# A change to a kernel

A Trainium2 kernel in Tile. Each change is traced through the code before it is run; then its result is given, and at the end why.

## The inputs

From the reference program:

~~~python
D_MODEL = 1024
BATCH = 1
SEQ = 512
DEPTH = 2
MIX_WIDTH = D_MODEL
S5_WIDTH = MIX_WIDTH // 2
S5_GROUP_DIM = 16
S5_GROUPS = S5_WIDTH // S5_GROUP_DIM
S5_STATE = 64
S5_DT_MIN = 1e-3
S5_DT_MAX = 1e-1
HG_WIDTH = MIX_WIDTH - S5_WIDTH
HG_HEADS = 4
HG_HEAD_DIM = HG_WIDTH // HG_HEADS
GLA_HEADS = 4
GLA_KEY_WIDTH = D_MODEL // 2
GLA_VALUE_WIDTH = D_MODEL
GLA_DK = GLA_KEY_WIDTH // GLA_HEADS
GLA_DV = GLA_VALUE_WIDTH // GLA_HEADS
GLA_GATE_RANK = 16
GLA_GATE_NORM = 16.0
CHUNK = 64
FFN_HIDDEN = -(-8 * D_MODEL // (3 * 256)) * 256
N_EVEN = (DEPTH + 1) // 2
N_ODD = DEPTH // 2
EVEN_IN = S5_WIDTH + 4 * HG_WIDTH
ODD_IN = 2 * GLA_KEY_WIDTH + 2 * GLA_VALUE_WIDTH
N_MOD = 6
EPS = 1e-6
kernel_name = "hybrid_s5_hgrn2_gla_adaln_block"
~~~

The reference program's inputs, by name, type and shape:

~~~text
x: float32 [1, 512, 1024]
c: float32 [1, 1024]
ada_w: float32 [2, 1024, 6144]
ada_b: float32 [2, 6144]
norm_mix_g: float32 [2, 1024]
norm_ffn_g: float32 [2, 1024]
ev_w_in: float32 [1, 1024, 2560]
ev_w_out: float32 [1, 1024, 1024]
s5_lam_re: float32 [1, 32, 64]
s5_lam_im: float32 [1, 32, 64]
s5_b_re: float32 [1, 32, 64, 16]
s5_b_im: float32 [1, 32, 64, 16]
s5_c_re: float32 [1, 32, 16, 64]
s5_c_im: float32 [1, 32, 16, 64]
s5_d: float32 [1, 512]
s5_log_step: float32 [1, 32]
s5_w_glu: float32 [1, 512, 512]
s5_b_glu: float32 [1, 512]
hg_lb_logits: float32 [3, 512]
hg_norm_g: float32 [1, 128]
od_w_in: float32 [1, 1024, 3072]
od_w_a1: float32 [1, 1024, 16]
od_w_a2: float32 [1, 16, 512]
od_b_a: float32 [1, 512]
gla_norm_g: float32 [1, 256]
od_w_out: float32 [1, 1024, 1024]
ffn_w1: float32 [2, 1024, 2816]
ffn_w3: float32 [2, 1024, 2816]
ffn_w2: float32 [2, 2816, 1024]
final_norm_g: float32 [1024]
~~~

## The kernel

This version passes the check below. Parts that the changes do not touch are left out, as marked.

~~~python
import math
from contextlib import ExitStack, nullcontext
import concourse.bass as bass
import concourse.tile as tile
from concourse import mybir
from concourse._compat import with_exitstack
F32 = mybir.dt.float32
F32R = mybir.dt.float32r
U32 = mybir.dt.uint32
U8 = mybir.dt.uint8
I32 = mybir.dt.int32
AF = mybir.ActivationFunctionType
ALU = mybir.AluOpType
AX = mybir.AxisListType
P = 128
D = 1024
T = 512
KT = D // P
NB = T // P
HID = 2816
S5W = 512
EPS = 1e-6
SLOTS = {"n": 4, "X": 4, "sc": 2, "r": 8, "s": 16, "t": 13}
TABLES = {
# ... lines 25 to 28 left out
TH = (slice(0, T // 2), slice(T // 2, T))
LEVELS = (1, 2, 4, 8, 16, 32, 64)
MAGIC = 12582912.0
TWO_PI = 6.2831850051879883
# ... lines 33 to 44 left out
):
# ... lines 46 to 48 left out
    cp = ctx.enter_context(tc.tile_pool(name="cp", bufs=1))
    wp = ctx.enter_context(tc.tile_pool(name="wp", bufs=3))
    xp = ctx.enter_context(tc.tile_pool(name="xp", bufs=1))
    hp = ctx.enter_context(tc.tile_pool(name="hp", bufs=2))
    tp = ctx.enter_context(tc.tile_pool(name="tp", bufs=1))
    ap = ctx.enter_context(tc.tile_pool(name="ap", bufs=2))
    sp = ctx.enter_context(tc.tile_pool(name="sp", bufs=4))
    pm = ctx.enter_context(tc.tile_pool(name="pm", bufs=4, space=bass.MemoryType.PSUM))
    pa = ctx.enter_context(tc.tile_pool(name="pa", bufs=2, space=bass.MemoryType.PSUM))
    def tt(name, tag, shape=(P, T), dtype=F32):
        return tp.tile(list(shape), dtype, tag=tag, name=name, bufs=SLOTS[tag])
    def sm(name, shape, dtype=F32, bufs=4):
        return sp.tile(list(shape), dtype, name=name, tag=name, bufs=bufs)
    def const(name, shape, dtype=F32):
        return cp.tile(list(shape), dtype, name=name, tag=name)
    def mm_ps(name, shape=(P, T)):
        return pm.tile(list(shape), F32, tag="mm", name=name)
    def ps_a(name, shape=(P, T)):
        return pa.tile(list(shape), F32, tag="a", name=name)
    def ps_b(name, shape=(P, T)):
        return pa.tile(list(shape), F32, tag="b", name=name)
    V, A, G, PE = nc.vector, nc.scalar, nc.gpsimd, nc.tensor
    def act(o, i, f, **kw):
        return A.activation(out=o, in_=i, func=f, **kw)
    table = {"set": None, "last": None}
    order = mybir.DependencyInfo(mybir.DependencyClass.NoSync, mybir.DependencyReason.DATA)
    def tact(o, i, f, **kw):
        def queue(new):
            if table["last"] is not None:
                tc.add_manual_dep(new.ins, table["last"].ins.name, order, reason="table sets in order")
            table["last"] = new
        if table["set"] != TABLES[f]:
            table["set"] = TABLES[f]
            queue(A.preload_act_table_set(TABLES[f]))
        ins = act(o, i, f, **kw)
        queue(ins)
        return ins
    def ttv(e, o, a, b, op):
        e.tensor_tensor(out=o, in0=a, in1=b, op=op)
    def tsv(e, o, a, s1, op0, s2=None, op1=None):
        if s2 is None:
            e.tensor_scalar(out=o, in0=a, scalar1=s1, scalar2=None, op0=op0)
        else:
            e.tensor_scalar(out=o, in0=a, scalar1=s1, scalar2=s2, op0=op0, op1=op1)
    def stt(o, a, s, b, op0, op1):
        V.scalar_tensor_tensor(out=o, in0=a, scalar=s, in1=b, op0=op0, op1=op1)
# ... lines 95 to 100 left out
    xin = hp.tile([P, NB, D], F32, tag="h", name="xin", bufs=2)
# ... lines 102 to 140 left out
    V.tensor_copy(out=cols2, in_=tps[:, 0:32])
# ... lines 142 to 144 left out
    V.tensor_copy(out=cols1, in_=tps[:, 0:P])
    def ada_loads():
        for l, pieces in later:
            n = 2 * len(pieces)
            r = P // n
            src = ada_w[l].rearrange("(k z r) n -> k r z n", z=2, r=r)
            for k in range(4 * n):
                wr = wp.tile([P, 2, T], F32, tag="ar", name=f"ar{l}{pieces[0]}{k}", bufs=2)
                for g in range(n):
                    c0 = pieces[g // 2] * D + g % 2 * T
                    nc.sync.dma_start(out=wr[g * r : g * r + r], in_=src[k, :, :, c0 : c0 + T])
                for j in range(2):
                    yield wr[:, j, :]
    def ada_run():
        loads = ada_loads()
        nxt = [next(loads) for _ in range(2)]
        for l, pieces in later:
            n = 2 * len(pieces)
            acc = ap.tile([P, T], F32, tag="acc", name=f"acc{l}{pieces[0]}", bufs=1)
# ... lines 164 to 189 left out
    def ada_steps():
        n, upto = pace
        for _ in range(n):
            if len(done) < 2 + upto:
                next(ada, None)
    def ada_need(*ps):
        while not done.issuperset(ps):
            next(ada)
    pace = [0, 0]
    xT = [xp.tile([P, T], F32, name=f"x{m}", tag=f"x{m}") for m in range(KT)]
    def wraw(src, nk, name, cols=P):
        raw = wp.tile([P, nk, cols], F32, tag="raw", name=f"raw_{name}", bufs=3)
        nc.sync.dma_start(out=raw, in_=src.rearrange("(k p) n -> p k n", p=P))
        return raw
    def wsplit(raw, nk, name, cols=P, e=nc.vector):
        hi = wp.tile([P, nk, cols], F32R, tag="whi", name=f"whi_{name}", bufs=3)
        act(hi, raw, AF.Copy)
        lo = wp.tile([P, nk, cols], F32R, tag="wlo", name=f"wlo_{name}", bufs=3)
        ttv(e, lo, raw, hi.bitcast(F32), ALU.subtract)
        return hi, lo
    def wload(src, nk, name, cols=P):
        w = wsplit(wraw(src, nk, name, cols), nk, name, cols)
        ada_steps()
        return w
    def split(e, src, name, th, tl):
        hi = tt(f"hi_{name}", th, dtype=F32R)
        lo = tt(f"lo_{name}", tl, dtype=F32R)
        act(hi, src, AF.Copy)
        ttv(e, lo, src, hi.bitcast(F32), ALU.subtract)
        return hi, lo
    def blocks(w, cols=slice(0, P)):
        return [tuple(z[:, k, cols] for z in w) for k in range(w[0].shape[1])]
    def proj(ps, ws, acts, ts=slice(0, T), ks=None):
        n = len(ws)
        for i, ((hi, lo), (ah, al)) in enumerate(zip(ws, acts, strict=True)):
            if ks and i not in ks:
                continue
            PE.matmul(ps, lhsT=hi, rhs=ah[:, ts], start=(i == 0), stop=False)
            PE.matmul(ps, lhsT=hi, rhs=al[:, ts], start=False, stop=False)
            ins = PE.matmul(ps, lhsT=lo, rhs=ah[:, ts], start=False, stop=(i == n - 1))
        return ins
    def proj_halves(todo, acts):
        for ts in TH:
            for ps, ws in todo:
                proj(ps[:, ts], ws, acts, ts)
    def proj_tok(src, acts, name):
        half = KT // 2
        ws = [wload(src[i * half * P : (i + 1) * half * P, :], half, f"{name}{i}", 2 * P) for i in range(2)]
        res = []
        for b0 in range(0, NB, 2):
            ps = mm_ps(f"{name}{b0}", (P, 2, 2 * P))
            for i in range(2):
                o = ps[:, i, :]
                s = slice((b0 + i) * P, (b0 + i + 1) * P)
                for k in range(KT):
# ... lines 245 to 248 left out
                    PE.matmul(o, lhsT=al[:, s], rhs=hi, start=False, stop=(k == KT - 1))
            res.append(ps)
        return res
    eps = const("eps", [P, 1])
    G.memset(eps, EPS)
    def inv_rms(name, ss, n, table=True):
        rs, t, v = (sm(f"{name}{i}", ss.shape) for i in ("rs", "nt", "nv"))
        if table:
            tact(rs, ss, AF.Sqrt, scale=1.0 / n, bias=eps)
        tsv(V, v, ss, 1.0 / n, ALU.mult, EPS, ALU.add)
        if table:
# ... lines 260 to 268 left out
    def norm_stats(name, z):
        ts, nb, pst, tag = TH[z], NB // 2, (ps_a, ps_b)[z], "nX"[z]
        sums = tt(f"na_{name}", tag, (P, 2, T // 2))
        for m in range(KT):
            sq = sums[:, m] if m < 2 else tt(f"nsq_{name}{m}", tag, (P, T // 2))
            act(sq, xT[m][:, ts], AF.Square)
            if 1 < m < KT - 1:
                i = int(m not in (2, 4))
                ttv(V if i and not z else G, sums[:, i], sums[:, i], sq, ALU.add)
        parts = [sums[:, 0], sums[:, 1], sq]
        ps = pst(f"nst_{name}", (P, nb + 1, P))
        rb, st = ps[:, 0:nb, :], ps[:, nb, 0:nb]
        for i, q in enumerate(parts):
            for b in range(nb):
                PE.matmul(st, lhsT=q[:, b * P : (b + 1) * P], rhs=eb[:, b, 0:nb],
# ... lines 284 to 286 left out
        for b in range(nb):
            tsv(V, dg[:, b, :], ident, rs[:, b : b + 1], ALU.mult)
            PE.matmul(rb[:, b, :], lhsT=ones, rhs=dg[:, b, :], start=True, stop=True)
        return rb.rearrange("p b t -> p (b t)")
    def norm_parts(name):
        hh = hp.tile([P, KT, T], F32R, tag="h", name=f"hhi_{name}", bufs=2)
        hl = hp.tile([P, KT, T], F32R, tag="h", name=f"hlo_{name}", bufs=2)
        return [(hh[:, m, :], hl[:, m, :]) for m in range(KT)]
    def norm_out(xn, parts, q, l, base, m):
        hh, hl = parts[m]
        gain, shift = gsc[:, q, m : m + 1], mod[:, l, base + m : base + m + 1]
        act(hh, xn, AF.Identity, scale=gain, bias=shift)
        t = tt(f"ht{l}{m}", "t")
        stt(t, xn, gain, hh.bitcast(F32), ALU.mult, ALU.subtract)
        tsv(V, hl, t, shift, ALU.add)
    def norm_mod(q, l, base, name, parts, z):
        ada_need((l, base // 8), (l, base // 8 + 1))
        rb = norm_stats(f"{name}{z}", z)
        ts = TH[z]
        for m in range(KT):
            hh, hl = (i[:, ts] for i in parts[m])
            shift = mod[:, l, base + m : base + m + 1]
            hf = tt(f"hf_{name}{z}{m}", "nX"[z], (P, T // 2))
            stt(hf, rb, gsc[:, q, m : m + 1], xT[m][:, ts], ALU.mult, ALU.mult)
            act(hh, hf, AF.Identity, bias=shift)
            stt(hl, hf, shift, hh.bitcast(F32), ALU.add, ALU.subtract)
    def ada_first_loads(half):
        tags = iter("s" * 15 + "n")
        ws = []
        for k in range(KT):
            for i in (1, 0):
                w = tt(f"ar0{i}{half}{k}", next(tags))
                nc.sync.dma_start(out=w, in_=ada_w[0, k * P : (k + 1) * P, i * D + half * T : i * D + half * T + T])
                ws.append(w)
        return ws
    def after(ins):
        return tc.issue_after(ins.ins) if ins is not None else nullcontext()
    def ada_first(half, ws, rows=(), fold=lambda: None):
# ... lines 325 to 338 left out
        rsb = tt(f"rsb{half}", "sc")[0:1, :]
        act(rsb, row, AF.Copy)
        with after(last if KT in rows else None):
            for m in range(4):
                PE.matmul(fp[:, m : m + 1], lhsT=acc[:, m * P : (m + 1) * P], rhs=ones[:, 0:1], start=True, stop=True)
            for m in range(4):
                ins = PE.matmul(fp[:, 4 + m : 5 + m], lhsT=rsb[:, m * P : (m + 1) * P], rhs=ones[0:1, 0:1],
                                start=True, stop=True)
        for i in range(2):
            c0 = i * 8 + half * 4
# ... lines 349 to 352 left out
        return ins, gsc_
    def residual(ps, m, l, i, ts=slice(0, T)):
        ada_need((l, i))
        gate = mod[:, l, 8 * i + m : 8 * i + m + 1]
        stt(xT[m][:, ts], ps, gate, xT[m][:, ts], ALU.mult, ALU.add)
    msk = const("msk", [P, len(LEVELS) * 64], U8)
    cidx = tt("cidx", "X", (P, P))
    nc.scalar.dma_start(out=cidx, in_=cst[:, P + 2 : 2 * P + 2])
    mrow = tt("mrow", "X", (P, len(LEVELS) * 64))
    nc.scalar.dma_start(out=mrow, in_=lmask)
    V.tensor_copy(out=msk, in_=mrow)
    def core(os, name, Q, K, cum, gs, vw, dv, tag, pst, nw):
        sc = tt(f"sc_{name}", "sc", (P, NB, P))
        ps = pst(f"dgp_{name}", (P, NB, P))
        for w in range(NB):
            s = slice(w * P, (w + 1) * P)
            PE.matmul(ps[:, w, :], lhsT=K[:, s], rhs=Q[:, s], start=True, stop=True)
        ttv(V, sc, ps, ident.unsqueeze(1).to_broadcast([P, NB, P]), ALU.mult)
        for li, b in enumerate(LEVELS):
            n = T // (2 * b)
            X = tt(f"X_{name}{b}", "X")
            xv, cv, qv, kv = (z.rearrange("p (n b) -> p n b", b=2 * b) for z in (X, cum, Q, K))
            tot = cv[:, :, b - 1 : b].to_broadcast([P, n, b])
            tact(xv[:, :, b:], cv[:, :, b:], AF.Exp, scale=gs)
            if b > 1:
                ttv(G, xv[:, :, :b], tot, cv[:, :, :b], ALU.subtract)
                tact(xv[:, :, :b], xv[:, :, :b], AF.Exp, scale=gs)
                ttv(V, xv[:, :, :b], xv[:, :, :b], kv[:, :, :b], ALU.mult)
            ttv(V, xv[:, :, b:], xv[:, :, b:], qv[:, :, b:], ALU.mult)
# ... lines 382 to 384 left out
            for w in range(NB):
                PE.matmul(
                    ps[:, w, :].rearrange("p (n b) -> p n b", b=b),
                    lhsT=(X if b > 1 else K)[:, w * P : (w + 1) * P],
                    rhs=xv[:, w * nb : (w + 1) * nb, b:], start=True, stop=True,
                )
            V.copy_predicated(
# ... lines 392 to 397 left out
        e0 = tt(f"e0_{name}", tag)
        tact(e0, cum, AF.Exp, scale=gs)
        el = sm("el", [P, NB])
        V.tensor_copy(out=el, in_=e0[:, P - 1 : T : P])
        ttv(G, e0, e0, Q, ALU.mult)
        kh = tt(f"kh_{name}", "X", (P, 3, P))
        c3 = cum[:, 0 : 3 * P].rearrange("p (w t) -> p w t", t=P)
        ttv(G, kh, c3[:, :, P - 1 : P].to_broadcast([P, 3, P]), c3, ALU.subtract)
        tact(kh, kh, AF.Exp, scale=gs)
        ttv(G, kh, kh, K[:, 0 : 3 * P].rearrange("p (w t) -> p w t", t=P), ALU.mult)
        yield
        ps = pst(f"kht_{name}", (P, 3, P))
        for w in range(3):
            PE.transpose(ps[:, w, :], kh[:, w, :], ident)
        kt = tt(f"kT_{name}", "X", (P, 3, P))
        act(kt, ps, AF.Copy)
        st = [None]
        for w in range(3):
            ps = pst(f"st_{name}{w}", (P, dv))
            PE.matmul(ps, lhsT=kt[:, w, :], rhs=vw(w), start=True, stop=True)
            if w * dv % (2 * P) == 0:
                S2 = sm("S", [P, 2 * P])
            S = S2[:, w * dv % (2 * P) :][:, 0:dv]
            if w == 0:
                V.tensor_copy(out=S, in_=ps)
            else:
                stt(S, st[w], el[:, w : w + 1], ps, ALU.mult, ALU.add)
            st.append(S)
        yield
        for w0 in range(0, NB, nw):
            po = pst(f"o_{name}{w0}", (P, nw, dv))
            for w in range(w0, w0 + nw):
                o = po[:, w - w0, :]
                PE.matmul(o, lhsT=sc[:, w, :], rhs=vw(w), start=True, stop=(w == 0))
                if w:
                    PE.matmul(o, lhsT=e0[:, w * P : (w + 1) * P], rhs=st[w], start=False, stop=True)
            os.append((po, range(w0, w0 + nw)))
    def in_step(*runs):
        runs = list(runs)
        while runs:
            runs = [r for r in runs if next(r, runs) is not runs]
    def head_out(name, os, gate, dv, rtag, pst, table):
        res = [tuple(tt(f"{i}_y_{name}{v}", rtag, dtype=F32R) for i in ("hi", "lo")) for v in range(dv // P)]
        def run():
            for po, ws in os:
                n = len(ws)
                ts = slice(ws[0] * P, (ws[-1] + 1) * P)
                ss = sm("ss", [P, n])
                y = tt(f"y_{name}{ws[0]}", "X", (P, n, dv))
                for i in range(n):
                    act(y[:, i, :], po[:, i, :], AF.Square, accum_out=ss[:, i : i + 1])
                rs = inv_rms("h", ss, dv, table)
                for i, w in enumerate(ws):
                    stt(y[:, i, :], po[:, i, :], rs[:, i : i + 1], gate(w), ALU.mult, ALU.mult)
                for v, (hi, lo) in enumerate(res):
                    ps = pst(f"yT_{name}{v}{ws[0]}", (P, n * P))
                    for i in range(n):
                        PE.transpose(ps[:, i * P : (i + 1) * P], y[:, i, v * P : (v + 1) * P], ident)
                    act(hi[:, ts], ps, AF.Copy)
                    ttv(V, lo[:, ts], ps, hi[:, ts].bitcast(F32), ALU.subtract)
                yield
        return res, run()
    def lower_bounds():
        lbm = const("lbm", [P, 12, 4])
        lg_ = [cols2[:, 16 + 4 * i : 20 + 4 * i] for i in range(3)]
        z = [lbm[:, i, :] for i in range(8)]
        ttv(V, z[0], lg_[0], lg_[1], ALU.max)
        ttv(V, z[0], z[0], lg_[2], ALU.max)
        for i in range(3):
            ttv(V, z[1 + i], lg_[i], z[0], ALU.subtract)
            tact(z[1 + i], z[1 + i], AF.Exp)
        ttv(V, z[4], z[1], z[2], ALU.add)
        ttv(V, z[4], z[4], z[3], ALU.add)
        V.reciprocal(out=z[4], in_=z[4])
# ... lines 472 to 476 left out
    def s5_params():
        A_, B_ = prow[:, 2, :], prow[:, 3, :]
        tact(lsrow, lsrow, AF.Exp)
        db = lsrow.unsqueeze(2).to_broadcast([16, 2, 64])
        for i in range(2):
            ttv(G, prow[:, 2 + i, :].rearrange("j (g p) -> j g p", g=2),
                prow[:, i, :].rearrange("j (g p) -> j g p", g=2), db, ALU.mult)
        ps = ps_b("pps")
        for i in range(4):
            PE.transpose(ps[:, i * 16 : (i + 1) * 16], prow[:, i, :], ident[0:16, 0:16])
        PE.transpose(ps[0:32, 64:80], drow, ident[0:16, 0:16])
        pc = const("pc", [P, 80])
        V.tensor_copy(out=pc[:, 0:64], in_=ps[:, 0:64])
        V.tensor_copy(out=pc[0:32, 64:80], in_=ps[0:32, 64:80])
        lr, li, a, b = (pc[:, i * 16 : (i + 1) * 16] for i in range(4))
        s = const("s5s", [P, 24, 16])
        n, r, sh, ch, sb, cm, ea, p, em, m, e1r, e1i, t0, t1, den, cr, ci, fr, rho, fh, fl, t2 = (s[:, i, :] for i in range(22))
        tact(ea, a, AF.Exp)
        tact(rho, a, AF.Exp, scale=4.0)
        lbs.append(lower_bounds())
        tsv(G, n, b, 1.0 / (2 * math.pi), ALU.mult, MAGIC, ALU.add)
        tsv(G, n, n, MAGIC, ALU.subtract)
        tsv(G, t0, n, PI2_A, ALU.mult)
        ttv(G, r, b, t0, ALU.subtract)
        tsv(G, t0, n, PI2_B, ALU.mult)
        ttv(G, r, r, t0, ALU.subtract)
        tsv(G, t0, n, PI2_C, ALU.mult)
        ttv(G, r, r, t0, ALU.subtract)
        tsv(G, fr, r, 4.0 / (2 * math.pi), ALU.mult)
        tsv(G, t2, fr, MAGIC, ALU.add, MAGIC, ALU.subtract)
        ttv(G, fr, fr, t2, ALU.subtract)
        fr_r = const("s5fr", [P, 16], F32R)
        G.tensor_copy(out=fr_r, in_=fr)
        G.tensor_copy(out=fh, in_=fr_r.bitcast(F32))
        ttv(G, fl, fr, fh, ALU.subtract)
        tact(sh, r, AF.Sin, scale=0.5)
        act(t1, r, AF.Abs)
        tact(ch, t1, AF.Sin, scale=-0.5, bias=hpic)
        ttv(V, sb, sh, ch, ALU.mult)
        tsv(V, sb, sb, 2.0, ALU.mult)
# ... lines 517 to 521 left out
        tsv(V, em, ea, -1.0, ALU.add)
        mk = const("s5mk", [P, 16], U32)
        act(t0, a, AF.Abs)
        tsv(V, mk, t0, 0.35, ALU.is_lt)
        V.copy_predicated(out=em, mask=mk, data=p)
# ... lines 527 to 533 left out
        V.reciprocal(out=den, in_=den)
# ... lines 535 to 539 left out
        ttv(V, t1, e1r, li, ALU.mult)
        ttv(V, t0, t0, t1, ALU.subtract)
        ttv(V, ci, t0, den, ALU.mult)
        L = const("s5L", [P, 2, 16, 5])
# ... lines 544 to 546 left out
        V.tensor_copy(out=L[:, 1, :, 1], in_=e1i)
        for k in range(2, 5):
            i, j = k // 2, k - k // 2
            ttv(V, t0, L[:, 0, :, i], L[:, 0, :, j], ALU.mult)
            ttv(V, t1, L[:, 1, :, i], L[:, 1, :, j], ALU.mult)
            ttv(V, L[:, 0, :, k], t0, t1, ALU.subtract)
            ttv(V, t0, L[:, 0, :, i], L[:, 1, :, j], ALU.mult)
            ttv(V, t1, L[:, 1, :, i], L[:, 0, :, j], ALU.mult)
            ttv(V, L[:, 1, :, k], t0, t1, ALU.add)
        return L, cr, ci, rho, fh, fl, pc
    def s5_in_out_loads():
        bn = wp.tile([P, 2, 16, 16], F32, tag="ar", name="bn", bufs=2)
        cn = wp.tile([P, 2, 4, 2, 64], F32, tag="ar", name="cn", bufs=2)
        for i, src in enumerate((s5_b_re, s5_b_im)):
            nc.sync.dma_start(out=bn[:, i], in_=src[0].rearrange("(j g) p h -> (g p) j h", g=2))
        for i, src in enumerate((s5_c_re, s5_c_im)):
            for g in range(2):
                nc.sync.dma_start(out=cn[:, i, :, g, :], in_=src[0].rearrange("(q g) h p -> (g h) q p", g=8))
        return [bn[:, i] for i in range(2)], cn
    def s5_in_out(prm, bn, cn):
# ... lines 567 to 569 left out
        for i in range(2):
            u = const(f"s5b{i}", [P, 16, 16])
            v = tt(f"bv{i}", "s", (P, 16, 16))
            ttv(G, u, bn[i], crb, ALU.mult)
            ttv(G, v, bn[1 - i], cib, ALU.mult)
            ttv(G, u, u, v, ALU.add if i else ALU.subtract)
            bb.append(u)
        Cc = const("s5c", [P, 2, 16, 16])
        for i in range(2):
            z = cn[:, i]
# ... lines 580 to 582 left out
            ps = ps.rearrange("p q j g h -> p (q j) g h")
            for g, hs in enumerate(halves):
                act(Cc[hs, i], ps[hs, :, g, :], AF.Copy, scale=1.0 - 2.0 * i)
        return bb, Cc
    def s5_mats(q):
        L, pc = prm[0], prm[6]
        bb, Cc = bc
        js = slice(q * 4, q * 4 + 4)
        def cmul(xr, xi, k0, neg, name):
            sh = [P, 4, 4, 16]
            xr, xi = (z.unsqueeze(2).to_broadcast(sh) for z in (xr, xi))
            lr, li = (L[:, z, js, k0 : k0 + 4].unsqueeze(3).to_broadcast(sh) for z in (0, 1))
            t = [tt(f"{name}{q}{z}", "s", (P, 2, 4, 4, 16)) for z in "ab"]
            ttv(G, t[0][:, 0], xr, lr, ALU.mult)
            ttv(G, t[0][:, 1], xi, li, ALU.mult)
            ttv(G, t[0][:, 0], t[0][:, 0], t[0][:, 1], ALU.add if neg else ALU.subtract)
            ttv(G, t[1][:, 0], xi, lr, ALU.mult)
            ttv(G, t[1][:, 1], xr, li, ALU.mult)
            ttv(G, t[1][:, 0], t[1][:, 0], t[1][:, 1], ALU.subtract if neg else ALU.add)
            dst = [tt(f"{name}d{q}{i}", "s", (P, 4, 4, 32)) for i in range(2)]
            for i in range(2):
                G.memset(dst[i], 0.0)
                for g, hs in enumerate(halves):
                    act(dst[i][hs, :, :, g * 16 : g * 16 + 16], t[i][hs, 0], AF.Copy)
            return [z.rearrange("p j k c -> p j (k c)") for z in dst]
        B = cmul(bb[0][:, js, :], bb[1][:, js, :], 0, False, "B")
        W = cmul(Cc[:, 0, js, :], Cc[:, 1, js, :], 1, True, "W")
        mp = ps_b(f"M{q}", (P, 4, 16))
        for j in range(4):
            for i in range(2):
                PE.matmul(mp[:, j, :], lhsT=B[i][:, j, :], rhs=Cc[:, i, q * 4 + j, :], start=(i == 0), stop=(i == 1))
        mv = sm("s5M", [P, 4, 2, 16], bufs=1)
        ttv(V, mv, mp.unsqueeze(2).to_broadcast([P, 4, 2, 16]),
            gpar.unsqueeze(1).unsqueeze(3).to_broadcast([P, 4, 2, 16]), ALU.mult)
        mv = mv.rearrange("p j g h -> p j (g h)")
        Km = tt(f"K{q}", "s", (P, 4, 4, 32))
        G.memset(Km, 0.0)
        dk = sm("dk", [32, 4, 32], bufs=1)
        ttv(V, dk, ident[0:32, 0:32].unsqueeze(1).to_broadcast([32, 4, 32]),
            pc[0:32, 64 + q * 4 : 68 + q * 4].unsqueeze(2).to_broadcast([32, 4, 32]), ALU.mult)
        ttv(V, dk, mv[0:32], dk, ALU.add)
        for k in range(4):
            for s in range(4 - k):
                r = 3 - s
                act(Km[32 * r : 32 * r + 32, :, s + k, :], dk if k == 0 else mv[32 * k : 32 * k + 32], AF.Copy)
        Wn = []
        for i in range(2):
            ps = ps_b(f"wnp{q}{i}", (P, 4, P))
            for j in range(4):
                PE.transpose(ps[:, j, :], B[i][:, j, :], ident)
            w = tt(f"wn{q}{i}", "s", (P, 4, P))
            act(w, ps, AF.Copy)
            Wn.append(w)
        return Km, Wn, W
    def s5_tables(q):
# ... lines 638 to 643 left out
        ttv(G, ph, fh[:, js].unsqueeze(2).to_broadcast(shp), cb, ALU.mult)
        tsv(V, cosT, ph, MAGIC, ALU.add, MAGIC, ALU.subtract)
        ttv(G, ph, ph, cosT, ALU.subtract)
        ttv(G, cosT, fl[:, js].unsqueeze(2).to_broadcast(shp), cb, ALU.mult)
        ttv(G, ph, ph, cosT, ALU.add)
        tsv(V, ph, ph, 0.5, ALU.min, -0.5, ALU.max)
        act(cosT, ph, AF.Abs)
        tact(cosT, cosT, AF.Sin, scale=-TWO_PI, bias=hpic)
        tact(ph, ph, AF.Sin, scale=TWO_PI)
        return cosT, ph
    def s5_block(q, uT, mats, rot):
        rho = prm[3]
        Km, Wn, (Wr, Wi) = mats
        cosT, sinT = rot
        shp = [P, 4, P]
        U = tt(f"U{q}", "X" if q < 3 else "s", (P, 4, P))
        for j in range(4):
            for s in range(4):
                r = 3 - s
                V.tensor_copy(out=U[32 * r : 32 * r + 32, j, :], in_=uT[32 * j : 32 * j + 32, s:T:4])
        vps = []
        for i in range(2):
            ps = ps_b(f"vps{q}{i}", (P, 4, P))
            for j in range(4):
                PE.matmul(ps[:, j, :], lhsT=Wn[i][:, j, :], rhs=U[:, j, :], start=True, stop=True)
            vps.append(ps)
        t = [tt(f"rz{q}{z}", "s", shp) for z in "abcd"]
        ttv(V, t[0], vps[0], cosT, ALU.mult)
        ttv(V, t[1], vps[1], sinT, ALU.mult)
        ttv(V, t[2], vps[1], cosT, ALU.mult)
        ttv(V, t[3], vps[0], sinT, ALU.mult)
        ttv(V, t[0], t[0], t[1], ALU.add)
        ttv(G, t[2], t[2], t[3], ALU.subtract)
        z = [t[1], t[3]]
        for i in range(2):
            for j in range(4):
                V.tensor_tensor_scan(
                    out=z[i][:, j, :], data0=rho[:, q * 4 + j : q * 4 + j + 1].to_broadcast([P, P]),
                    data1=t[2 * i][:, j, :], initial=0.0, op0=ALU.mult, op1=ALU.add)
        ttv(V, t[0], z[0], cosT, ALU.mult)
        ttv(G, t[2], z[1], sinT, ALU.mult)
        ttv(V, t[0], t[0], t[2], ALU.subtract)
        ttv(V, z[0], z[0], sinT, ALU.mult)
        ttv(G, z[1], z[1], cosT, ALU.mult)
        ttv(V, z[0], z[0], z[1], ALU.add)
        yp = ps_b(f"yp{q}", (P, 4, P))
        for j in range(4):
            PE.matmul(yp[:, j, :], lhsT=Km[:, j].rearrange("p t c -> p (t c)"), rhs=U[:, j, :], start=True, stop=False)
            PE.matmul(yp[:, j, 1:], lhsT=Wr[:, j, :], rhs=t[0][:, j, 0 : P - 1], start=False, stop=False)
            PE.matmul(yp[:, j, 1:], lhsT=Wi[:, j, :], rhs=z[0][:, j, 0 : P - 1], start=False, stop=True)
        yf = tt(f"yf{q}", "r")
        for j in range(4):
            for s in range(4):
                act(yf[32 * j : 32 * j + 32, s:T:4], yp[32 * s : 32 * s + 32, j, :], AF.Copy)
        return yf
    def s5_glu(yf):
        for y in yf:
            tact(y, y, AF.Gelu_apprx_tanh)
        wg = []
        for k in range(4):
            w = tt(f"wg{k}", "s")
            nc.sync.dma_start(out=w, in_=s5_w_glu[0, k * P : (k + 1) * P, :])
            wg.append(w)
        res = []
        for m in range(4):
            ps = mm_ps(f"glu{m}")
            for k in range(4):
                PE.matmul(ps, lhsT=wg[k][:, m * P : (m + 1) * P], rhs=yf[k], start=(k == 0), stop=(k == 3))
            y = tt(f"ys{m}", "s")
            tact(y, ps, AF.Sigmoid, bias=cols2[:, 12 + m : 13 + m])
            ttv(G, y, y, yf[m], ALU.mult)
            res.append(split(V, y, f"ys{m}", "s", "s"))
        return res
    def ffn(l, h, then):
        w1, w3, w2 = ffn_w1[l], ffn_w3[l], ffn_w2[l]
        nh = HID // P
        t0 = 0
        for part, n in enumerate((12, 10)):
            gs = []
            for t in range(t0, t0 + n):
                pace[:] = 2 * int(part > 0 or t > 1), 10
                cs_ = slice(t * P, (t + 1) * P)
                ups = []
                for i, w in ((1, w1), (3, w3)):
                    w = wload(w[:, cs_], KT, f"f{i}_{l}{t}")
                    ups.append(((mm_ps if t else (ps_a, ps_b)[i // 3])(f"f{i}_{l}{t}"), blocks(w)))
                    if t:
                        proj(*ups[-1], h)
                if not t:
                    proj_halves(ups, h)
                (pa_, _), (pb_, _) = ups
                g = tt(f"g{l}{t}", "n")
                tact(g, pa_, AF.Silu)
                ttv(V, g, g, pb_, ALU.mult)
                gs.append(split(V, g, f"g{l}{t}", "s", "t"))
            rows = slice(t0 * P, (t0 + n) * P)
            nm = KT - 2 * part
            for m in range(nm):
                ws = []
                for i in range(2):
                    r0 = (t0 + i * n // 2) * P
                    ws += blocks(wload(w2[r0 : r0 + n // 2 * P, m * P : (m + 1) * P], n // 2, f"c{l}{part}{m}{i}"))
                ps = mm_ps(f"f2_{l}{part}{m}")
                proj(ps, ws, gs)
                residual(ps, m, l, 5)
                if part:
                    then(m, None)
            t0 += n
        ws = []
        for k in range(0, n, 2):
            r0 = (t0 - n + k) * P
            raw = wp.tile([P, 2, 2 * P], F32, tag="raw", name=f"raw_d{l}{k}", bufs=3)
            nc.sync.dma_start(out=raw, in_=w2[r0 : r0 + 2 * P, nm * P :].rearrange("(k p) n -> p k n", p=P))
            w = split(V, raw.rearrange("p k n -> p (k n)"), f"d{l}{k}", *("rr" if k < 8 else "tt"))
            ws += [tuple(q[:, j * 2 * P : (j + 1) * 2 * P] for q in w) for j in range(2)]
        for z, ts in enumerate(TH):
            for m in range(nm, KT):
                ps = mm_ps(f"f2_{l}{m}{z}", (P, T // 2))
                c = slice((m - nm) * P, (m - nm + 1) * P)
                proj(ps, [tuple(q[:, c] for q in w) for w in ws], gs, ts)
                residual(ps, m, l, 5, ts)
                then(m, z)
    def out_first(w, ys, l):
        n = len(ys)
        for m in range(KT):
            ws = wload(w[0 : n * P, m * P : (m + 1) * P], n, f"o{l}{m}")
            ps = mm_ps(f"op{l}{m}")
            proj(ps, blocks(ws), ys)
            residual(ps, m, l, 2)
    def out_rest(w, ys, l, then):
        n = len(ys)
        ws = []
        for k in range(n):
            raw = wp.tile([P, D], F32, tag="raw", name=f"raw_or{l}{k}", bufs=3)
            nc.sync.dma_start(out=raw, in_=w[D - (n - k) * P : D - (n - k - 1) * P, :])
            ws.append([split(V, raw[:, i * T : (i + 1) * T], f"or{l}{k}{i}", "s", "s") for i in range(D // T)])
        for z, ts in enumerate(TH):
            for m in range(0, KT, 2):
                ps = mm_ps(f"or{l}{m}{z}", (P, 2, T // 2))
                for j in (m, m + 1):
                    c = slice(j * P % T, j * P % T + P)
                    proj(ps[:, j - m], [tuple(q[:, c] for q in ws[k][j * P // T]) for k in range(n)], ys, ts)
                for j in (m, m + 1):
                    residual(ps[:, j - m], j, l, 2, ts)
            then(KT - 1, z)
    def then_norm(q, l, base, name, res):
        res += norm_parts(name)
        def then(m, z):
            if m == KT - 1 and z is not None:
                norm_mod(q, l, base, name, res, z)
        return then
# ... lines 795 to 798 left out
    us = [win[:, q * P : (q + 1) * P] for q in range(4)]
    raw = [wraw(us[q], KT, f"u{q}") for q in range(2)]
    aw.append(ada_first_loads(1))
    raw.append(wraw(us[2], KT, "u2"))
    crow = tt("crow", "n", (32, 2, P))
    crow = {n: crow[0 : 8 * n, n // 4, :].rearrange("k (g p) -> k g p", g=n) for n in (2, 4)}
    for n in (2, 4):
        for g in range(n):
            nc.sync.dma_start(out=crow[n][:, g, :], in_=c.rearrange("o (k p) -> (o k) p", p=P // n))
    bcl = s5_in_out_loads()
    _, gsc0 = ada_first(0, aw[0])
    xn = hp.tile([P, NB, D], F32, tag="h", name="xn", bufs=2)
    xss = sm("xss", [P, NB])
    for b in range(NB):
        act(xn[:, b, :], xtok[b], AF.Square, accum_out=xss[:, b : b + 1])
    xrs = inv_rms("x", xss, D, False)
    for m in range(KT):
        ps = mm_ps(f"xps{m}")
        for b in range(NB):
            PE.transpose(ps[:, b * P : (b + 1) * P], xtok[b][:, m * P : (m + 1) * P], ident)
        act(xT[m], ps, AF.Copy)
    for b in range(NB):
        if b % 2:
            act(xn[:, b, :], xtok[b], AF.Copy, scale=xrs[:, b : b + 1])
        else:
            tsv(V, xn[:, b, :], xtok[b], xrs[:, b : b + 1], ALU.mult)
    h = norm_parts("m0")
    xns = []
    for m in range(KT):
        ps = (mm_ps if m < 4 else ps_b)(f"xnps{m}")
# ... lines 829 to 832 left out
        else:
            xns.append(tt(f"xnT{m}", "t"))
            act(xns[-1], ps, AF.Copy)
    ups = [mm_ps(f"u{q}") for q in range(4)]
    wu = [blocks(wsplit(raw[0], KT, "u0", e=G))]
    with after(gsc0):
        wu.append(blocks(wsplit(raw[1], KT, "u1", e=G)))
    second = range(4, KT)
    def u_part(q, ks):
        def run(ins):
            with after(ins):
                return proj(ups[q], wu[q], h, ks=ks)
        return run
    fold1, _ = ada_first(1, aw[1], {4: u_part(0, range(4)), KT: u_part(1, range(2))})
    raw.append(wraw(us[3], KT, "u3"))
    wu.append(blocks(wsplit(raw[2], KT, "u2")))
    for q in range(1, 3):
        u_part(q, range(2 if q == 1 else 0, 4))(fold1)
    bc = s5_in_out(prm, *bcl)
    for m in second:
        norm_out(xns[m - 4], h, 0, 0, 0, m)
    wu.append([])
    for i in range(2):
        w = split(V, raw[3][:, 4 * i : 4 * i + 4, :].rearrange("p k n -> p (k n)"), f"u3{i}", "t", "t")
        wu[3] += blocks([z.rearrange("p (k n) -> p k n", n=P) for z in w])
    u_part(3, range(4))(fold1)
    tps = ps_b("tps")
    for n in (2, 4):
        PE.transpose(tps[:, 8 * n : 16 * n], crow[n].rearrange("k g p -> k (g p)"), ident[0 : 8 * n, 0 : 8 * n])
        tact(conds[n], tps[:, 8 * n : 16 * n], AF.Silu)
    rot = [s5_tables(q) for q in range(4)]
    for q in range(4):
        proj(ups[q], wu[q], h, ks=second)
    ng = const("ng", [P, 2 * P])
    hng = ng[:, 0:P]
    nc.scalar.dma_start(out=hng, in_=hg_norm_g.partition_broadcast(P).rearrange("p o n -> p (o n)"))
    def tok_tiles(src, name, f, tag):
        os = [tt(f"{name}{i}s", tag, (P, 2, 2 * P)) for i in range(2)]
        f(os, proj_tok(src, h, name))
        return os
    def keep(os, pss):
        for o, ps in zip(os, pss):
            act(o, ps, AF.Copy)
    def hg_gate(os, pss):
        for o, ps in zip(os, pss):
            tact(o, ps, AF.Sigmoid)
            ttv(V, o, o, ps, ALU.mult)
            o4 = o.rearrange("p w (g n) -> p (w g) n", g=2)
            ttv(G, o4, o4, hng.unsqueeze(1).to_broadcast([P, 4, P]), ALU.mult)
    def hg_fq(hd):
        c0 = S5W + hd * P
        hi, lo = wload(win[:, c0 : c0 + P], KT, f"hq{hd}")
        psq = mm_ps(f"hq{hd}")
        proj(psq, blocks((hi, lo)), h)
        c0 = S5W + 512 + hd * P
        hi, lo = wload(win[:, c0 : c0 + P], KT, f"hf{hd}")
        ps = (ps_a if hd < 2 else mm_ps)(f"hf{hd}")
        proj(ps, blocks((hi, lo)), h)
        Q = tt(f"hq{hd}", "t")
        K = tt(f"hk{hd}", "t")
        lg = tt(f"lg{hd}", "t")
        tact(Q, psq, AF.Sigmoid)
        tact(lg, ps, AF.Sigmoid)
        tact(K, ps, AF.Sigmoid, scale=-1.0)
        ttv(V, Q, Q, psq, ALU.mult)
        tsv(V, K, K, oml[:, hd : hd + 1], ALU.mult)
        return Q, K, lg
    def hg_ln(hd, fq):
        tact(fq[2], fq[2], AF.Ln, scale=oml[:, hd : hd + 1], bias=lb[:, hd : hd + 1])
    def hg_v(pr):
        c0 = S5W + 2 * 512 + pr * 2 * P
        return tok_tiles(win[:, c0 : c0 + 2 * P], f"hv{pr}", keep, "t")
    def hg_g(pr):
        c0 = S5W + 3 * 512 + pr * 2 * P
        return tok_tiles(win[:, c0 : c0 + 2 * P], f"hg{pr}", hg_gate, "n")
    def hg_core(hd, os, fq, vt, pst):
        cs_ = slice((hd % 2) * P, (hd % 2 + 1) * P)
        return core(os, f"h{hd}", *fq, 1.0, lambda w: vt[w // 2][:, w % 2, cs_], P, "t", pst, 4 if hd < 2 else 2)
    def hg_out(hd, os, gt, pst):
        cs_ = slice((hd % 2) * P, (hd % 2 + 1) * P)
        return head_out(f"h{hd}", os, lambda w: gt[w // 2][:, w % 2, cs_], P, "r", pst, hd > 1)
    def hg_outs(*runs):
        in_step(*(r for _, r in runs))
        return sum((res for res, _ in runs), [])
    yfs = []
    heads = []
    mats = [s5_mats(0)]
    def s5_next():
        q = len(yfs)
        yfs.append(s5_block(q, ups[q], mats[q], rot[q]))
        if q < 3:
            mats.append(s5_mats(q + 1))
    os = [[] for _ in range(4)]
    pace[:] = 2, 3
    s5_next()
    fq0 = hg_fq(0)
    s5_next()
    v0 = hg_v(0)
    fq1 = hg_fq(1)
    s5_next()
    g0 = hg_g(0)
    hg_ln(0, fq0)
    hg_ln(1, fq1)
    in_step(hg_core(0, os[0], fq0, v0, ps_a), hg_core(1, os[1], fq1, v0, ps_a))
    s5_next()
    v1 = hg_v(1)
    fq2 = hg_fq(2)
    heads += hg_outs(hg_out(0, os[0], g0, ps_a), hg_out(1, os[1], g0, ps_a))
    fq3 = hg_fq(3)
    pace[0] = 8
    g1 = hg_g(1)
    ys = s5_glu(yfs)
    hg_ln(2, fq2)
    hg_ln(3, fq3)
    in_step(hg_core(2, os[2], fq2, v1, ps_a), hg_core(3, os[3], fq3, v1, ps_b))
    heads += hg_outs(hg_out(2, os[2], g1, ps_a), hg_out(3, os[3], g1, ps_b))
    out_first(ev_w_out[0], ys + heads[:2], 0)
    a1 = tt("a1", "X", (P, KT, 16))
    nc.sync.dma_start(out=a1, in_=od_w_a1[0].rearrange("(k p) n -> p k n", p=P))
    a1h = const("a1h", [P, KT, 16], F32R)
    a1l = const("a1l", [P, KT, 16], F32R)
    act(a1h, a1, AF.Copy)
    ttv(V, a1l, a1, a1h.bitcast(F32), ALU.subtract)
    a2 = tt("a2", "X", (16, 512))
    nc.sync.dma_start(out=a2, in_=od_w_a2[0])
    h = []
    out_rest(ev_w_out[0], heads[2:], 0, then_norm(1, 0, 24, "f0", h))
    h1 = []
    ffn(0, h, then_norm(2, 1, 0, "m1", h1))
    h = h1
    win = od_w_in[0]
    def gla_qk(hd, i):
        c0 = 512 * i + hd * P
        w = wload(win[:, c0 : c0 + P], KT, f"g{'qk'[i]}{hd}")
        return (mm_ps if hd or i else ps_b)(f"g{'qk'[i]}{hd}"), blocks(w)
    qk = [gla_qk(0, i) for i in range(2)]
    ps = ps_a("ga1")
    proj_halves([(ps[0:16, :], [(a1h[:, k, :], a1l[:, k, :]) for k in range(KT)])] + qk, h)
    ga = tt("ga", "X")
    V.tensor_copy(out=ga[0:16, :], in_=ps[0:16, :])
    gng = ng
    nc.scalar.dma_start(out=gng, in_=gla_norm_g.partition_broadcast(P).rearrange("p o n -> p (o n)"))
    def gla_gate(os, pss):
        for o, ps in zip(os, pss):
            tact(o, ps, AF.Silu)
            ttv(G, o, o, gng.unsqueeze(1).to_broadcast([P, 2, 2 * P]), ALU.mult)
    heads = []
    for hd in range(4):
        ps = mm_ps(f"ga2{hd}")
        PE.matmul(ps, lhsT=a2[:, hd * P : (hd + 1) * P], rhs=ga[0:16, :], start=True, stop=True)
        tag, pst = (("s", ps_b), ("t", ps_a))[hd % 2]
        zt = tt(f"gz{hd}", "n")
        lg = tt(f"glg{hd}", tag)
        bcol = cols2[:, 28 + hd : 29 + hd]
        act(lg, ps, AF.Abs, bias=bcol)
        tsv(V, zt, ps, bcol, ALU.add, 0.0, ALU.min)
        tact(lg, lg, AF.Exp, scale=-1.0)
        tact(lg, lg, AF.Ln, bias=1.0)
        ttv(G, lg, zt, lg, ALU.subtract)
        Q, K = (tt(f"g{i}{hd}", tag) for i in "qk")
        for i, z in enumerate((Q, K)):
            ps, w = qk[i] if hd == 0 else gla_qk(hd, i)
            if hd:
                proj(ps, w, h)
            act(z, ps, AF.Copy, scale=(P ** -0.5, 1.0)[i])
        c0 = 1024 + hd * 256
        vt = tok_tiles(win[:, c0 : c0 + 2 * P], f"gv{hd}", keep, tag)
        c0 = 2048 + hd * 256
        gt = tok_tiles(win[:, c0 : c0 + 2 * P], f"gr{hd}", gla_gate, tag)
        os = []
        in_step(core(os, f"g{hd}", Q, K, lg, 1.0 / 16.0, lambda w, vt=vt: vt[w // 2][:, w % 2, :], 2 * P, tag, pst, 2))
        if hd == 3:
            out_first(od_w_out[0], heads, 1)
        heads += hg_outs(head_out(f"g{hd}", os, lambda w, gt=gt: gt[w // 2][:, w % 2, :], 2 * P, "r" if hd < 2 else tag, pst, hd == 3))
    h = []
    out_rest(od_w_out[0], heads[6:], 1, then_norm(3, 1, 24, "f1", h))
    fg = [tt(f"fg{i}", "X") for i in range(2)]
    for i in range(2):
        nc.sync.dma_start(out=fg[i], in_=final_norm_g[i * T : (i + 1) * T].partition_broadcast(P))
    fss = const("fss", [P, KT, NB])
    fin = {}
    def finish(m, z):
        if "x" not in fin:
            fin["x"] = hp.tile([P, NB, D], F32, tag="h", name="xfin", bufs=2)
        bs = range(NB) if z is None else range(z * NB // 2, (z + 1) * NB // 2)
        n, s = len(bs), slice(bs[0], bs[-1] + 1)
        ps = ps_a(f"fin{m}{z}", (P, n, P))
        for i, b in enumerate(bs):
            PE.transpose(ps[:, i, :], xT[m][:, b * P : (b + 1) * P], ident)
        sq = tt(f"fsq{m}{z}", "n", (P, n, P))
        g = fg[m // 4][:, m % 4 * P : m % 4 * P + P]
        if m < KT - 1 or z is None:
            ttv(V, fin["x"][:, s, m * P : (m + 1) * P], ps, g.unsqueeze(1).to_broadcast([P, n, P]), ALU.mult)
            act(sq, ps, AF.Square)
            V.tensor_reduce(out=fss[:, m, s], in_=sq, op=ALU.add, axis=AX.X)
            return
        for i, b in enumerate(bs):
            act(sq[:, i, :], ps[:, i, :], AF.Square, accum_out=fss[:, m, b : b + 1])
        ss = sm("fs", [P, n])
        V.tensor_reduce(out=ss, in_=fss[:, :, s].rearrange("p m b -> p b m"), op=ALU.add, axis=AX.X)
        rs = inv_rms("f", ss, D)
        for i, b in enumerate(bs):
            ob = wp.tile([P, D], F32, tag=("raw", "ar")[z], name=f"ob{b}", bufs=3 - z)
            q = (nc.sync, nc.scalar)[i % 2 * z]
            for c in (slice(0, D // 2), slice(D // 2, m * P)):
                xb = fin["x"][:, b, c]
                if c.start or not z and i:
                    act(ob[:, c], xb, AF.Copy, scale=rs[:, i : i + 1])
                else:
                    tsv(V, ob[:, c], xb, rs[:, i : i + 1], ALU.mult)
# ... lines 1043 to 1048 left out
_INS = ['x', 'c', 'ada_w', 'ada_b', 'norm_mix_g', 'norm_ffn_g', 'ev_w_in', 'ev_w_out',
        's5_lam_re', 's5_lam_im', 's5_b_re', 's5_b_im', 's5_c_re', 's5_c_im', 's5_d', 's5_log_step',
        's5_w_glu', 's5_b_glu', 'hg_lb_logits', 'hg_norm_g', 'od_w_in', 'od_w_a1', 'od_w_a2', 'od_b_a',
        'gla_norm_g', 'od_w_out', 'ffn_w1', 'ffn_w3', 'ffn_w2', 'final_norm_g']
def _constants():
    import numpy as np
    p = np.arange(P)
    cst = np.zeros((P, 2 * P + 2), np.float32)
    cst[:, 0:P] = np.eye(P)
    cst[:, P] = (p // 16) % 2 == 0
    cst[:, P + 1] = (p // 16) % 2 == 1
    cst[:, P + 2 :] = p[None, :]
    cols = np.arange(64)
    lm = [((p[:, None] // (2 * b) == cols[None, :] // b) & (p[:, None] % (2 * b) < b)) for b in LEVELS]
    return cst, np.concatenate(lm, axis=1).astype(np.float32)
def kernel(**inputs):
# ... lines 1065 to 1072 left out
    for name, a in named:
        arrays[f"in_{name}_dram"] = a
        args.append(nc.dram_tensor(f"in_{name}_dram", a.shape, mybir.dt.from_np(a.dtype), kind="ExternalInput").ap())
    args.append(nc.dram_tensor("out_dram", (1, T, D), F32, kind="ExternalOutput").ap())
    with tile.TileContext(nc, schedule_with_timeline_sim=True) as tc:
        trunk(tc, *args)
    r = run_bass_kernel_spmd(nc, [arrays], core_ids=[0])
    return r.results[0]["out_dram"]
~~~

## The check

Each version is built for the chip and then run in the instruction-level simulator with its race detector on. The run must end, and the outputs must be finite and agree with the reference within bounds. A version can fail by a data race, a semaphore race, a deadlock, NaN or inf, wrong values, a read of memory that it has not written, or a refusal by the build. The simulator fills memory that was never written with NaN and refuses most reads of bytes that still belong to an earlier tile. Tile gives a tile its slot at its first write; tiles of one tag take their slots in the order in which the code first writes them, while other ready work may be reordered; a deadlock over slots is found when the kernel is built.

## Change 1, to the kernel above

~~~diff
--- before.py
+++ after.py
@@ -703,12 +703,12 @@
         for k in range(4):
             w = tt(f"wg{k}", "s")
             nc.sync.dma_start(out=w, in_=s5_w_glu[0, k * P : (k + 1) * P, :])
-            wg.append(w)
+            wg.append(split(G, w, f"wg{k}", "s", "s"))
+        yr = [split(V, y, f"yr{k}", "r", "r") for k, y in enumerate(yf)]
         res = []
         for m in range(4):
             ps = mm_ps(f"glu{m}")
-            for k in range(4):
-                PE.matmul(ps, lhsT=wg[k][:, m * P : (m + 1) * P], rhs=yf[k], start=(k == 0), stop=(k == 3))
+            proj(ps, [tuple(z[:, m * P : (m + 1) * P] for z in w) for w in wg], yr)
             y = tt(f"ys{m}", "s")
             tact(y, ps, AF.Sigmoid, bias=cols2[:, 12 + m : 13 + m])
             ttv(G, y, y, yf[m], ALU.mult)
@@ -949,12 +949,15 @@
     out_first(ev_w_out[0], ys + heads[:2], 0)
     a1 = tt("a1", "X", (P, KT, 16))
     nc.sync.dma_start(out=a1, in_=od_w_a1[0].rearrange("(k p) n -> p k n", p=P))
-    a1h = const("a1h", [P, KT, 16], F32R)
-    a1l = const("a1l", [P, KT, 16], F32R)
-    act(a1h, a1, AF.Copy)
-    ttv(V, a1l, a1, a1h.bitcast(F32), ALU.subtract)
-    a2 = tt("a2", "X", (16, 512))
-    nc.sync.dma_start(out=a2, in_=od_w_a2[0])
+    a1r = const("a1r", [P, KT, 32], F32R)
+    act(a1r[:, :, 0:16], a1, AF.Copy)
+    ttv(V, a1r[:, :, 16:32], a1, a1r[:, :, 0:16].bitcast(F32), ALU.subtract)
+    a2 = tt("a2", "n", (96, 512))
+    for i in range(6):
+        nc.sync.dma_start(out=a2[16 * i : 16 * i + 16, :], in_=od_w_a2[0])
+    a2r = tt("a2r", "X", (96, 512), F32R)
+    act(a2r, a2, AF.Copy)
+    ttv(V, a2r[64:96, :], a2[64:96, :], a2r[64:96, :].bitcast(F32), ALU.subtract)
     h = []
     out_rest(ev_w_out[0], heads[2:], 0, then_norm(1, 0, 24, "f0", h))
     h1 = []
@@ -967,9 +970,16 @@
         return (mm_ps if hd or i else ps_b)(f"g{'qk'[i]}{hd}"), blocks(w)
     qk = [gla_qk(0, i) for i in range(2)]
     ps = ps_a("ga1")
-    proj_halves([(ps[0:16, :], [(a1h[:, k, :], a1l[:, k, :]) for k in range(KT)])] + qk, h)
-    ga = tt("ga", "X")
-    V.tensor_copy(out=ga[0:16, :], in_=ps[0:16, :])
+    for ts in TH:
+        for k in range(KT):
+            for i, z in enumerate(h[k]):
+                PE.matmul(ps[0:32, ts], lhsT=a1r[:, k, :], rhs=z[:, ts], start=(k + i == 0), stop=(k + i == KT))
+        for p, ws in qk:
+            proj(p[:, ts], ws, h, ts)
+    ga = tt("ga", "X", dtype=F32R)
+    for i in (0, 64):
+        act(ga[i : i + 32, :], ps[0:32, :], AF.Copy)
+    ttv(V, ga[32:64, :], ps[0:32, :], ga[0:32, :].bitcast(F32), ALU.subtract)
     gng = ng
     nc.scalar.dma_start(out=gng, in_=gla_norm_g.partition_broadcast(P).rearrange("p o n -> p (o n)"))
     def gla_gate(os, pss):
@@ -979,7 +989,7 @@
     heads = []
     for hd in range(4):
         ps = mm_ps(f"ga2{hd}")
-        PE.matmul(ps, lhsT=a2[:, hd * P : (hd + 1) * P], rhs=ga[0:16, :], start=True, stop=True)
+        PE.matmul(ps, lhsT=a2r[:, hd * P : (hd + 1) * P], rhs=ga[0:96, :], start=True, stop=True)
         tag, pst = (("s", ps_b), ("t", ps_a))[hd % 2]
         zt = tt(f"gz{hd}", "n")
         lg = tt(f"glg{hd}", tag)
~~~

### Trace

1. The diff, hunk by hunk.
 - `s5_glu` weights: `wg` becomes four pairs `split(G, w, ..., "s", "s")` (tag `s`, 16 slots, F32R).
 - `s5_glu` activations: new `yr`, four pairs `split(V, y, ..., "r", "r")` (tag `r`, 8 slots). `proj` replaces the plain matmul, and `yf[m]` is still read in the last multiply.
 - `a1h`/`a1l` become one const `a1r` [P, 8, 32]. `a2` becomes a (96, 512) tile of tag `n`, filled by six DMAs. `a2r` (tag `X`, F32R) is new.
 - `ga1`: 32 output rows, 16 matmuls per half. `ga` (tag `X`, F32R) is written at partitions 0, 32 and 64.
 - `ga2`: contraction over 96 rows instead of 16.

2. `wg` on tag `s`. For k = 0 the first writes are the raw `w`, then `hi_wg0`, then `lo_wg0`; after k = 3 there are 12 tiles. Each raw tile dies after its subtract, leaving 8 live. Do the `ys` tiles still fit? At m = 0, `y`, `hi_ys0` and `lo_ys0` bring the total first written to 15. At m = 1, `y` makes 16, and `hi_ys1` needs a slot that a raw `wg` tile has given back. At m = 3 the count is 8 `wg` + 6 finished `ys` halves + `y` = 15. `hi_ys3` makes 16, and `lo_ys3` would be a 17th. The `wg` tiles have their last reader in the m = 3 `proj`, which runs before `y` is even written, so they can be released without `lo_ys3`. Tag `s` has room for this order.

3. Operands of the new `proj`. `zip(ws, acts, strict=True)` gets 4 and 4. Each `ws` element is an F32R [P, 128] slice and each activation is F32R [P, 512]. The output is one 2 KiB bank. `start` is true only at i = 0, and `stop` only on the third matmul of i = 3. The subtract on `G` touches SBUF only.

4. `yr` on tag `r`. `SLOTS["r"]` is 8. The first writes of this tag whose tiles are still live at `s5_glu`, in code order:
 - `yf = tt(f"yf{q}", "r")` from three `s5_next()` calls: yf0, yf1, yf2.
 - A fourth `s5_next()` after the first pair of cores: yf3. Four slots are taken.
 - `heads += hg_outs(hg_out(0, ...), hg_out(1, ...))`. `head_out` makes `hi` and `lo` with `rtag` = "r" and `dv // P` = 1, so two tiles per head and four in all. All eight slots are taken.
 Then `s5_glu(yfs)` writes `hi_yr0` as the ninth tile. Which slot can it get?

5. The releases, one holder at a time.
 - The head tiles are read by `out_first(ev_w_out[0], ys + heads[:2], 0)`. That `proj` takes `ys` first and the heads last in one accumulation, and `ys` is the result of `s5_glu`. Those four stay held until `s5_glu` has produced its result.
 - yf0 is read by the Gelu in place, by `split(V, y, "yr0", ...)` and last by `ttv(G, y, y, yf[m], ALU.mult)` at m = 0. That multiply needs `tact(y, ps, AF.Sigmoid, ...)`, which needs `ps` from `proj(ps, ..., yr)`.
 - yf1, yf2 and yf3 have their last reads in the same multiply at m = 1, 2, 3, behind the same kind of `proj`.

6. Is there a way round the chain? The m = 0 `proj` loops over all four of `yr`, so it needs eight further `r` tiles before any `yf` is free. `hi_yr0` waits for a release; each release waits for the m = 0 multiply or for `out_first`; both wait for `hi_yr0`. Reordering ready work cannot help, because nothing in the loop is ready. Even with the four head tiles discounted, 4 `yf` + 8 `yr` = 12 tiles must be live together for the m = 0 `proj`, against 8 slots. The old code added no `r` tile here: it fed `yf[k]` straight to the matmul. The cycle therefore exists on every schedule.

7. The `a1r` const takes 8 × 32 × 4 = 1024 bytes per partition; `a1h` and `a1l` took 512 each, so there is no growth. Columns 0:16 are written by `act`, columns 16:32 by the subtract, and all 32 are read only afterwards.

8. `a2`: the six DMAs fill rows 0 to 95 in steps of 16. `a2r` rows 0:96 get the rounded copy, then rows 64:96 are overwritten with the remainder. Both SBUF inputs of that subtract start at partition 64, so the unequal-quadrant hang in the Trainium skill's VectorE page does not arise. `a2r` holds one `X` slot for a long time, as `a2` did.

9. The `ga1` loop. The first matmul has k + i = 0 and starts. A middle one, k = 3 and i = 1, has sum 4 and does neither. The last, k = 7 and i = 1, has sum 8 = KT and stops; no earlier pair reaches 8. The second half starts anew in the same bank. The Trainium skill's PSUM page says `first_mm` clears bits and not data, and the first half is complete by then, so its sums remain.

10. `ga` rows: 0:32 rounded, 64:96 rounded, 32:64 remainder, so all 96 rows read by `ga2` are written. The subtract for 32:64 has one PSUM input and one SBUF input. Against `a2r`, the products are rounded × rounded, remainder × rounded and rounded × remainder. Rows 16:32 of each group carry the `a1` remainder against the same `a2` rows, so the sum is the intended one. No fault here.

11. Weighing. The left-out parts of `core` and `inv_rms` do not alter step 5, whose `tt(..., "r")` calls and last readers are all printed. The GLA gate hunks close at steps 7 to 10 and tag `s` closes at step 2. The `r` tag is oversubscribed on every schedule, with the ninth tile waiting on its own consumer. The forecast is a slot deadlock found while the kernel is built, at `hi_yr0`, before any value is computed.

Verdict before the run: it deadlocks (chance of passing: 3 in 100).

### Result

The version deadlocked.

~~~text
DeadlockException: Deadlock detected!
Tile hi_yr0_2633 (needed by I-2635, InstActivation from kernel.py::72) is waiting for a slot of tag 'r' of pool 'tp' (bufs=8); all of that tag's slots are held by hi_y_h00_2283, hi_y_h10_2285, lo_y_h00_2284, lo_y_h10_2286, yf0_898, yf1_1142, yf2_1507, yf3_2053.
Tile whi_o03_3174 (needed by I-3175, InstActivation from kernel.py::72) is waiting for a slot of tag 'whi' of pool 'wp' (bufs=3); all of that tag's slots are held by whi_o00_3080, whi_o01_3122, whi_o02_3148.
Tile raw_o06_3250 (needed by I-3251, InstDMACopy from kernel.py::202) is waiting for a slot of tag 'raw' of pool 'wp' (bufs=3); all of that tag's slots are held by raw_o03_3172, raw_o04_3198, raw_o05_3224.
Tile ar052_3837 (needed by I-3838, InstDMACopy from kernel.py::155) is waiting for a slot of tag 'ar' of pool 'wp' (bufs=2); all of that tag's slots are held by ar050_3089, ar051_3801.
If the tiles on a line above must be live at the same time, raise bufs= for their tag or give some of them another tag.
  line 1087, in kernel: with tile.TileContext(nc, schedule_with_timeline_sim=True) as tc:
~~~

## Trying a fix

Steps 4 to 6 found this fault. The message's `hi_yr0` is their ninth `r` tile; its eight holders, `yf0` to `yf3` and four `hi_y`/`lo_y` tiles, are theirs. The repair needs eight slots elsewhere: `X` is idle between cores, and `t` has five spare.

~~~diff
--- before.py
+++ after.py
@@ -705,5 +705,5 @@
             nc.sync.dma_start(out=w, in_=s5_w_glu[0, k * P : (k + 1) * P, :])
             wg.append(split(G, w, f"wg{k}", "s", "s"))
-        yr = [split(V, y, f"yr{k}", "r", "r") for k, y in enumerate(yf)]
+        yr = [split(V, y, f"yr{k}", "X", "t") for k, y in enumerate(yf)]
         res = []
         for m in range(4):
~~~

`X` gives four slots once the first cores and `head_out` finish. `t` holds `Q`, `K`, `lg` of heads 2 and 3 plus two `v1` tiles: eight, so four more make 12 of 13. The last `proj` frees all eight before the next cores need them. Tag `s` keeps step 2's count. The main risk is a left-out line holding an `X` slot here, or a hidden fault in the untested GLA gate; both look unlikely. Chance of passing: 85 in 100.

The patched version passed the check.

The pass confirms that the `r` cycle is gone and that tags `s`, `X` and `t` hold this layout; the patched version was not run on a chip. The patch cures the fault and keeps every split. It gives up room: the next cores' `X` tiles share slots with `hi_yr`. "idle between cores" is too wide, since `head_out` writes `y` there on `X`. No hunk was tested alone.

## Why change 1 failed

The deciding rule comes from the check and the message: a tile takes its slot at its first write, and a tag never has more live tiles than its `bufs`. A full tag is harmless while some holder can be released without the waiting tile. The old lines were safe because they asked tag `r` for nothing new once it was full.

On a chip. The build stops while the instructions are being ordered, so no program exists and nothing reaches a chip.

The trace in hindsight. The forecast was right, by the true cause, and steps 4 to 6 decided it. The count of step 6, 12 live `r` tiles against 8 slots, holds when recounted. The failing build stopped before it could bear out steps 2 and 7 to 10. The patched version keeps tag `s` as step 2 counted it and all the GLA gate lines, so its pass supports what those steps say of slots and values.

To carry over. When a change adds tiles to a tag, count every live tile of that tag, including ones from other functions whose reader needs the new result, and check that for each tile beyond `bufs` some holder can be released without that tile.
